# A change to a kernel

A Trainium2 kernel in Tile for eight cores. Each change is traced through the code before it is run; then its result is given, and at the end why.

## The inputs

From the reference program:

~~~python
D_MODEL = 1024
BATCH = 1
SEQ = 256
DEPTH = 1
POOL_WIDTH = D_MODEL // 2
POOL_WINDOWS = (2, 4, 8, 16)
POOL_GROUPS = len(POOL_WINDOWS)
POOL_GROUP_DIM = POOL_WIDTH // POOL_GROUPS
HEAD_DIM = 64
ATTN_WIDTH = D_MODEL - POOL_WIDTH
ATTN_HEADS = ATTN_WIDTH // HEAD_DIM
MIX_WIDTH = POOL_WIDTH + ATTN_WIDTH
MOBA_BLOCK = 256
MOBA_TOPK = 3
Q_CHUNK = 128
ROPE_THETA = 10000.0
MEM_LEN = 256
XATTN_HEADS = 4
XATTN_HEAD_DIM = D_MODEL // XATTN_HEADS
D_FF = 2816
CONV_WIDTH = 3
EPS = 1e-6
kernel_name = 'hybrid_pool_moba_xattn_convffn'
_drawn_inputs = setup_float32
def setup_float32(seed: int = 0) -> dict:
    key = jax.random.key(0)
    ks = jax.random.split(key, 24)
    f32 = jnp.float32
    def nrm(k, shape, scale):
        return jax.random.normal(k, shape, f32) * scale
    def gain(k, shape):
        return 1.0 + 0.1 * jax.random.normal(k, shape, f32)
    L = DEPTH
    return {
        'x': jax.random.normal(ks[0], (BATCH, SEQ, D_MODEL), f32),
        'mem': jax.random.normal(ks[1], (BATCH, MEM_LEN, D_MODEL), f32),
        'norm_mix_g': gain(ks[2], (L, D_MODEL)),
        'w_in': nrm(ks[3], (L, D_MODEL, POOL_WIDTH + 3 * ATTN_WIDTH), D_MODEL ** -0.5),
        'pool_w': nrm(ks[4], (L, POOL_GROUPS, POOL_GROUP_DIM, POOL_GROUP_DIM), POOL_GROUP_DIM ** -0.5),
        'pool_scale': gain(ks[5], (L, POOL_WIDTH)),
        'q_norm_g': gain(ks[6], (L, HEAD_DIM)),
        'k_norm_g': gain(ks[7], (L, HEAD_DIM)),
        'w_out': nrm(ks[8], (L, MIX_WIDTH, D_MODEL), MIX_WIDTH ** -0.5),
        'norm_xattn_g': gain(ks[9], (L, D_MODEL)),
        'norm_mem_g': gain(ks[10], (L, D_MODEL)),
        'w_xq': nrm(ks[11], (L, D_MODEL, D_MODEL), D_MODEL ** -0.5),
        'w_xkv': nrm(ks[12], (L, D_MODEL, 2 * D_MODEL), D_MODEL ** -0.5),
        'xq_norm_g': gain(ks[13], (L, XATTN_HEAD_DIM)),
        'xk_norm_g': gain(ks[14], (L, XATTN_HEAD_DIM)),
        'w_xo': nrm(ks[15], (L, D_MODEL, D_MODEL), D_MODEL ** -0.5),
        'norm_ffn_g': gain(ks[16], (L, D_MODEL)),
        'w_up': nrm(ks[17], (L, D_MODEL, 2 * D_FF), D_MODEL ** -0.5),
        'conv_w': nrm(ks[18], (L, CONV_WIDTH, 2 * D_FF), CONV_WIDTH ** -0.5),
        'conv_b': nrm(ks[19], (L, 2 * D_FF), 0.01),
        'w_down': nrm(ks[20], (L, D_FF, D_MODEL), D_FF ** -0.5),
    }
def setup_float32(seed=0):
    import zlib
    import numpy as np
    out = dict(_drawn_inputs(seed))
    spreads = {}
    factors = {'q_norm_g': 4.457,
     'k_norm_g': 4.672,
     'norm_xattn_g': 5.819,
     'norm_mem_g': 4.079,
     'xq_norm_g': 5.522,
     'xk_norm_g': 5.912,
     'conv_b': 28.457,
     'norm_ffn_g': 2.77}
    for name, (base, spread) in spreads.items():
        noise = np.random.default_rng([zlib.crc32(name.encode()), seed]).standard_normal(out[name].shape)
        drawn = base * np.exp(spread * noise) if base else spread * noise
        out[name] = __import__('jax').numpy.asarray(drawn.astype(out[name].dtype))
    for name, factor in factors.items():
        out[name] = (out[name] * factor).astype(out[name].dtype)
    return out
def setup_inputs():
    return {k: jnp.asarray(v).astype(jnp.bfloat16) for k, v in setup_float32(0).items()}
~~~

## The kernel

This version passes the check below.

~~~python
import ml_dtypes
import numpy as np
import concourse.bass as bass
from concourse import mybir
BF = mybir.dt.bfloat16
HF = mybir.dt.float16
F32 = mybir.dt.float32
AF = mybir.ActivationFunctionType
OP = mybir.AluOpType
AX = mybir.AxisListType
EPS = 1e-6
SHIFT = 1.0 / 16
ALL = ("core_a", "core_b", "hbm")
QUAD = ("core_a", "core_b")
def input_shard_spec():
    return {
        "w_out": (None, None, ALL),
        "w_xo": (None, None, ALL),
        "w_down": (None, None, ALL),
        "w_xq": (None, None, QUAD),
        "norm_xattn_g": (None, ALL),
        "norm_ffn_g": (None, ALL),
    }
def _constants():
    swap = np.zeros((128, 128), np.float32)
    sums = np.zeros((128, 128), np.float32)
    for a in range(2):
        for m in range(64):
            if m < 32:
                swap[64 * a + m + 32, 64 * a + m] = -1.0
            else:
                swap[64 * a + m - 32, 64 * a + m] = 1.0
        sums[64 * a : 64 * a + 64, 64 * a : 64 * a + 64] = 1.0 if a == 0 else 1.0 / 64
    pos = np.arange(256, dtype=np.float32)
    inv = (np.float32(10000.0) ** (-np.arange(32, dtype=np.float32) / np.float32(32))).astype(np.float32)
    ang = (pos[None, :] * inv[np.arange(128) % 32][:, None]).astype(np.float32)
    cs = np.concatenate([np.cos(ang), np.sin(ang)], axis=1)
    t = np.arange(256)
    bands = []
    for w in (2, 4, 8, 16):
        s = t[:, None]
        inside = (s <= t[None, :]) & (s > t[None, :] - w)
        cnt = np.minimum(t + 1, w)[None, :]
        b = inside / cnt - (s == t[None, :])
        bands.append(np.concatenate([b[0:128], b[128:256, 128:256]], axis=1))
    bands = np.stack(bands).astype(np.float32)
    bf = ml_dtypes.bfloat16
    c_b = np.concatenate([swap, sums], axis=1)
    return c_b.astype(bf), cs.astype(np.float16), bands.astype(bf)
def kernel(tc, ins, outs):
    nc = tc.nc
    out = outs[0][0]
    groups = [list(range(8))]
    cb_np, cs_np, band_np = _constants()
    cb_d = nc.inline_tensor(cb_np, name="const_b")
    cs_d = nc.inline_tensor(cs_np, name="cs_c")
    band_d = nc.inline_tensor(band_np, name="band_c")
    sel_d = nc.inline_tensor(np.eye(2, dtype=np.float32), name="sel_c")
    def gate(dma, inst):
        tc.add_manual_dep(
            dma.ins,
            inst.ins.name,
            mybir.DependencyInfo(mybir.DependencyClass.Sync, mybir.DependencyReason.DATA),
            reason="load order",
        )
    with (
        tc.sbuf_pool(name="sb", bufs=1) as sb,
        tc.psum_pool(name="pb", bufs=1) as pb,
        tc.psum_pool(name="pw", bufs=6) as pw,
    ):
        T = lambda name, shape, dt=BF: sb.tile(shape, dt, name=name)
        W = lambda name, shape, dt=F32: pw.tile(shape, dt, name=name, tag="w")
        mix_own = T("mix_own", [128, 256], HF)
        mix_gp, mix_ga = T("mix_gp", [128, 4, 256], HF), T("mix_ga", [128, 4, 256], HF)
        x1_own = [T(f"x1_own{t}", [128, 128], HF) for t in range(2)]
        x1_g = [T(f"x1_g{t}", [128, 8, 128], HF) for t in range(2)]
        s1_own, s1_g = T("s1_own", [128, 2], F32), T("s1_g", [128, 8, 2], F32)
        o_own = [T(f"o_own{a}", [128, 128], HF) for a in range(2)]
        o_g = [T(f"o_g{a}", [128, 8, 128], HF) for a in range(2)]
        x2_own = [T(f"x2_own{t}", [128, 128]) for t in range(2)]
        x2_g = T("x2_g", [128, 2, 8, 128])
        x2n_own = [T(f"x2n_own{t}", [128, 128]) for t in range(2)]
        x2n_g = T("x2n_g", [128, 2, 8, 128])
        s2_own, s2_g = T("s2_own", [128, 2], F32), T("s2_g", [128, 8, 2], F32)
        a_own = [T(f"a_own{j}", [118, 256]) for j in range(2)] + [T(f"a_own2{t}", [118, 128]) for t in range(2)]
        a_g = [T(f"a_g{j}", [118, 8, 256]) for j in range(2)] + [T(f"a_g2{t}", [118, 8, 128]) for t in range(2)]
        y_own = [T(f"y_own{t}", [128, 128]) for t in range(2)]
        y_g = [T(f"y_g{t}", [128, 8, 128]) for t in range(2)]
        shared = [mix_gp, mix_ga, *x1_g, s1_g, *o_g, x2_g, x2n_g, s2_g, *a_g, *y_g]
        x_sb = [T(f"x_sb{t}", [128, 1024]) for t in range(2)]
        m_sb = [T(f"m_sb{t}", [128, 1024]) for t in range(2)]
        cb, cs = T("cb", [128, 256]), T("cs", [128, 512], HF)
        swap, sums = cb[:, 0:128], cb[:, 128:256]
        masks = [T(name, [128, 128]) for name in ("ident", "causal", "causal_t")]
        ident, causal, causal_t = [m[:] for m in masks]
        for m in masks:
            nc.vector.memset(m[:], 0.0)
        for m, op, fill, step in (
            (ident, OP.not_equal, 1.0, -1),
            (causal, OP.is_ge, -1e30, -1),
            (causal_t, OP.is_ge, -1e30, 1),
        ):
            nc.gpsimd.affine_select(
                out=m, in_=m, compare_op=op, fill=fill, base=0, pattern=[[step, 128]], channel_multiplier=-step
            )
        nc.sync.dma_start(out=x_sb[0][:], in_=ins["x"][0, 0:128, :])
        gm, gmem = T("gm", [128, 8]), T("gmem", [128, 8])
        nc.scalar.dma_start(out=gm[:], in_=ins["norm_mix_g"][0].rearrange("(p k) -> p k", k=8))
        nc.scalar.dma_start(out=x_sb[1][:], in_=ins["x"][0, 128:256, :])
        nc.scalar.preload_act_table_set("natural_log_exp_and_others")
        pid = nc.sync.partition_id()
        grp = pid // 2
        ppe = nc.tensor.partition_id()
        half = nc.tensor.snap((ppe % 2) * 64)
        own = nc.tensor.snap(ppe * 128)
        wqk, wvu = T("wqk", [128, 8, 128]), T("wvu", [128, 8, 128])
        w_in = ins["w_in"][0].rearrange("(p k) n -> p k n", k=8)
        def load_in(dst, c0):
            nc.sync.dma_start(out=dst, in_=w_in[:, :, bass.ds(c0, dst.shape[2])])
        load_in(wqk[:, :, 0:64], pid * 64 + 512)
        load_in(wqk[:, :, 64:128], pid * 64 + 1024)
        nc.sync.dma_start(out=cs[:], in_=cs_d[:, :])
        nc.sync.dma_start(out=cb[:], in_=cb_d[:, :])
        load_in(wvu[:, :, 0:64], pid * 64 + 1536)
        load_in(wvu[:, :, 64:128], pid * 64)
        for t in range(2):
            nc.sync.dma_start(out=m_sb[t][:], in_=ins["mem"][0, t * 128 : t * 128 + 128, :])
        band = T("band", [128, 384])
        nc.sync.dma_start(
            out=band[:].unsqueeze(0).rearrange("o p t -> p o t"),
            in_=band_d[bass.ds(grp, 1), :, :].rearrange("o p t -> p o t"),
        )
        wkv = T("wkv", [128, 2, 8, 256])
        w_xkv = ins["w_xkv"][0].rearrange("(p k) n -> p k n", k=8)
        wq = T("wq", [128, 8, 256])
        sel = T("sel", [128, 2], F32)
        crow = T("crow", [8, 352])
        def load_kv(j, ks=slice(0, 8)):
            return [nc.sync.dma_start(out=wkv[:, j, ks], in_=w_xkv[:, ks, bass.ds(grp * 256 + 1024 * j, 256)])]
        def load_q():
            return [nc.sync.dma_start(out=wq[:], in_=ins["w_xq"][0].rearrange("(k p) n -> p k n", k=8))]
        def load_small():
            res = [nc.sync.dma_start(out=sel[:], in_=sel_d[bass.ds(pid % 2, 1), :].to_broadcast([128, 2]))]
            for v in range(2):
                cols = bass.ds(pid * 352 + 2816 * v, 352)
                res.append(nc.sync.dma_start(out=crow[3 * v : 3 * v + 3], in_=ins["conv_w"][0][:, cols]))
                res.append(nc.sync.dma_start(out=crow[6 + v : 7 + v], in_=ins["conv_b"][:, cols]))
            return res
        pool_w = T("pool_w", [128, 4, 128])
        nc.sync.dma_start(out=pool_w[:], in_=ins["pool_w"][0].rearrange("g (e j) c -> (g e) j c", j=4))
        wo_p, wo = T("wo_p", [128, 4, 128]), T("wo", [128, 8, 128])
        w_out = ins["w_out"][0]
        nc.sync.dma_start(out=wo_p[:], in_=w_out[0:512, :].rearrange("(g p) n -> p g n", g=4))
        load_kv(0)
        nc.sync.dma_start(out=wo[:, 4:8], in_=w_out[512:1024, :].rearrange("(q a) n -> q a n", a=4))
        load_small()
        gqk = T("gqk", [128, 1])
        pscale = T("pscale", [128, 4])
        g_x, g_f = T("g_x", [128, 1]), T("g_f", [128, 1])
        gxq, gxk = T("gxq", [128, 2]), T("gxk", [128, 2])
        gp = nc.gpsimd
        gp.dma_start(out=gqk[0:64], in_=ins["q_norm_g"][0].unsqueeze(1))
        gp.dma_start(out=gqk[64:128], in_=ins["k_norm_g"][0].unsqueeze(1))
        gp.dma_start(out=gmem[:], in_=ins["norm_mem_g"][0].rearrange("(p k) -> p k", k=8))
        gp.dma_start(out=pscale[:], in_=ins["pool_scale"][0].rearrange("(g p) -> p g", g=4))
        wxo = T("wxo", [128, 4, 2, 128])
        wu = T("wu", [128, 8 * 704 + 32])
        wd = T("wd", [118, 8, 3, 128])
        def load_xo():
            return [
                nc.sync.dma_start(
                    out=wxo[:].rearrange("p h a n -> p h (a n)"),
                    in_=ins["w_xo"][0].rearrange("(h p a) n -> p h (a n)", h=4, a=2),
                )
            ]
        def load_up(k0, k1, vs=(0, 1)):
            w_up = ins["w_up"][0].rearrange("(k p) n -> p k n", k=8)
            return [
                nc.sync.dma_start(
                    out=wu[:, k0 * 704 : k1 * 704].rearrange("p (k n) -> p k n", n=704)[:, :, v * 352 : v * 352 + 352],
                    in_=w_up[:, k0:k1, bass.ds(pid * 352 + 2816 * v, 352)],
                )
                for v in vs
            ]
        def load_down():
            w_dn = ins["w_down"][0].rearrange("(R q) n -> q R n", R=8)
            rows = ins["w_down"][0].rearrange("(R q) n -> R (q n)", R=8)
            res = []
            for h in range(2):
                res.append(
                    nc.sync.dma_start(
                        out=wd[0:117, 4 * h : 4 * h + 4].rearrange("p R j n -> p R (j n)"),
                        in_=rows[4 * h : 4 * h + 4, 0 : 351 * 128].rearrange("R (p m) -> p R m", p=117),
                    )
                )
            res.append(nc.sync.dma_start(out=wd[117:118, :, 0, :], in_=w_dn[351:352]))
            return res
        V, A, PE = nc.vector, nc.scalar, nc.tensor
        warm = T("warm", [128, 512])
        V.memset(warm[:], 0.0)
        ident_h, ident_f = T("ident_h", [128, 128], HF), T("ident_f", [128, 128], F32)
        pve = nc.vector.partition_id()
        half_v = nc.vector.snap((pve % 2) * 64)
        ones_c, ones_q = T("ones_c", [128, 1]), T("ones_q", [128, 1])
        ones_b, ones_k = T("ones_b", [128, 64]), T("ones_k", [128, 128])
        V.memset(ones_c[:], 1.0 / 1024)
        V.memset(ones_q[:], 1.0 / 256)
        V.memset(ones_b[:], 1.0)
        eps_c = T("eps_c", [128, 1], F32)
        V.memset(eps_c[:], EPS / 1024)
        eps_s = T("eps_s", [128, 1], F32)
        V.memset(eps_s[:], EPS * SHIFT * SHIFT)
        V.memset(ones_k[:], 1.0 / 256)
        uu = T("uu", [118, 6, 258])
        V.memset(uu[:, :, 0:2], 0.0)
        V.memset(wu[:, 8 * 704 :], 0.0)
        for buf in a_own[1:]:
            V.memset(buf[96:118], 0.0)
        with (
            tc.collective(replica_groups=groups, shared_outs=[b[:] for b in shared], sems=19) as cc,
            tc.manual_schedule(
                engines={mybir.EngineType.PE, mybir.EngineType.Activation, mybir.EngineType.DVE, mybir.EngineType.Pool}
            ),
        ):
            sems = list(cc.sems)
            PACK = "R (a p) f -> S (R p) a f"
            def send(dst, src, pattern="R p f -> S p R f", **sizes):
                s = sems.pop(0)
                n = cc.remote_dma_broadcast_einops(dst, src, remote_sem=s, repeat=pattern, sizes=sizes or None)
                cc.wait_inc(s, n, acquire=[dst])
            heat = pb.tile([128, 512], F32, name="heat")
            def keep_warm(n, dst=heat):
                for _ in range(n):
                    PE.matmul(dst[:], lhsT=warm[:, 0:128], rhs=warm[:], start=True, stop=True)
            junk, junk_v = T("junk", [128, 1024]), T("junk_v", [128, 1024])
            F = lambda name, shape: T(name, shape, F32)
            kw = dict(start=False, skip_group_check=True)
            acc = dict(stop=False, skip_group_check=True)
            first = dict(start=True, skip_group_check=True)
            tl = [slice(0, 128), slice(128, 256)]
            V.tensor_copy(junk_v[:, 0:64], warm[:, bass.ds(half_v, 64)])
            keep_warm(4)
            PE.matmul(heat[:], lhsT=warm[:, bass.ds(half, 128)], rhs=warm[:], start=True, stop=True)
            pa, pv, msx, rx = F("pa", [128, 2]), F("pv", [128, 2]), F("msx", [128, 2]), F("rx", [128, 2])
            gmf, gmemf, gqkf = F("gmf", [128, 8]), F("gmemf", [128, 8]), F("gqkf", [128, 1])
            ex2 = T("ex2", [128, 2, 2])
            gp.tensor_copy(gqkf[:], gqk[:])
            def squares_act(t):
                A.activation(junk[:, 0:512], x_sb[t][:, 0:512], AF.Square, accum_out=pa[:, t : t + 1])
            def squares_vector(t):
                V.scalar_tensor_tensor(
                    out=junk_v[:, 0:512],
                    in0=x_sb[t][:, 512:1024],
                    scalar=1.0 / 1024,
                    in1=x_sb[t][:, 512:1024],
                    op0=OP.mult,
                    op1=OP.mult,
                    accum_out=pv[:, t : t + 1],
                )
            def mean_square(t):
                c = slice(t, t + 1)
                V.scalar_tensor_tensor(
                    out=msx[:, c], in0=pa[:, c], scalar=1.0 / 1024, in1=pv[:, c], op0=OP.mult, op1=OP.add
                )
            def scaled_eps(t):
                for a, f in enumerate((64.0 * EPS * SHIFT * SHIFT, EPS * SHIFT * SHIFT)):
                    V.tensor_scalar(
                        ex2[:, t, a : a + 1], msx[:, t : t + 1], f, f * EPS, op0=OP.mult, op1=OP.add
                    )
            squares_act(0)
            squares_vector(0)
            V.tensor_scalar(gmf[:], gm[:], SHIFT, None, op0=OP.mult)
            xT = T("xT", [128, 8, 256], HF)
            tps = {}
            for t in range(2):
                tps[t] = [W("tp", [128, 4, 128], BF) for _ in range(2)]
                order = [(1, k - 4, k) for k in range(4, 8)] + [(0, k, k) for k in range(4)]
                for h, i, k in order:
                    PE.transpose(tps[t][h][:, i], x_sb[t][:].rearrange("q (p k) -> q k p", k=8)[:, k, :], ident)
            pr = {}
            for t in range(2):
                V.tensor_tensor(
                    out=xT[:, 0:4, tl[t]],
                    in0=tps[t][0][:],
                    in1=gmf[:, 0:4].unsqueeze(2).to_broadcast([128, 4, 128]),
                    op=OP.mult,
                )
                for k in range(4, 8):
                    A.activation(xT[:, k, tl[t]], tps[t][1][:, k - 4], AF.Copy, scale=gmf[:, k : k + 1])
                if t == 0:
                    squares_vector(1)
                pr[t] = W("pr", [128, 128])
                for i, k in enumerate((4, 5, 6, 0, 1, 2, 3, 7) if t == 0 else (4, 5, 6, 0, 1, 2, 3, 7)):
                    PE.matmul(pr[t][:], lhsT=wqk[:, k], rhs=xT[:, k, tl[t]], start=i == 0, stop=i == 7)
            squares_act(1)
            x12w = pb.tile([128, 512], F32, name="x12")
            x12 = [x12w[:, 0:128], heat[:, 0:128]]
            vu = x12
            def vu_matmuls(t, ks=range(8)):
                for k in ks:
                    PE.matmul(vu[t][:, 0:128], lhsT=xT[:, k, tl[t]], rhs=wvu[:, k], start=k == 0, stop=k == 7)
            sq, fq = T("sq", [128, 256]), F("fq", [64, 2, 256])
            t1, t2 = T("t1", [128, 256], HF), T("t2", [128, 256], HF)
            qkT = T("qkT", [64, 2, 256], HF)
            st, ro = {}, {}
            def stats_matmuls(t):
                st[t] = W("st", [64, 2, 128])
                for a in range(2):
                    PE.matmul(st[t][:, a], lhsT=sums[:, a * 64 : a * 64 + 64], rhs=sq[:, tl[t]], start=a == 0, **acc)
            def eps_matmuls(t):
                for a in range(2):
                    PE.matmul(st[t][:, a], lhsT=ex2[:, t, a : a + 1].to_broadcast([128, 64]), rhs=ident, stop=True, **kw)
            def rope(t, i):
                dst, off = ((t1, 0), (t2, 256))[i]
                V.scalar_tensor_tensor(
                    out=dst[:, tl[t]],
                    in0=pr[t][:],
                    scalar=gqkf[:],
                    in1=cs[:, off + t * 128 : off + t * 128 + 128],
                    op0=OP.mult,
                    op1=OP.mult,
                )
            rope(0, 0)
            rope(0, 1)
            for t in range(2):
                mean_square(t)
            for t in (1, 0):
                scaled_eps(t)
            A.activation(sq[:, tl[1]], pr[1][:], AF.Square)
            A.activation(sq[:, tl[0]], pr[0][:], AF.Square)
            sc, scr, sc2 = F("sc", [128, 2]), T("scr", [128, 2]), F("sc2", [128, 2])
            A.activation(rx[:], msx[:], AF.Ln, scale=SHIFT * SHIFT, bias=eps_s[:])
            A.activation(sc[:], msx[:], AF.Ln, bias=1.0)
            A.activation(rx[:], rx[:], AF.Exp, scale=-0.5)
            rope(1, 0)
            rope(1, 1)
            s_q, s_k, ov = {}, {}, {}
            for t in (1, 0):
                stats_matmuls(t)
                eps_matmuls(t)
                A.activation(fq[:, :, tl[t]], st[t][:], AF.Ln)
            for t in (1, 0):
                A.activation(fq[:, :, tl[t]], fq[:, :, tl[t]], AF.Exp, scale=-0.5)
            for t in range(2):
                ro[t] = W("ro", [64, 2, 128])
                for i, (mat, src) in enumerate(((ident, t1), (swap, t2))):
                    for a in range(2):
                        PE.matmul(
                            ro[t][:, a],
                            lhsT=mat[:, a * 64 : a * 64 + 64],
                            rhs=src[:, tl[t]],
                            start=a == 0 and i == 0,
                            stop=i == 1,
                            skip_group_check=True,
                        )
            vu_matmuls(0)
            for t in range(2):
                n = 128 * t
                s_q[t], s_k[t] = W("s_q", [128, n + 128]), W("s_k", [128, n + 128])
                PE.matmul(s_q[t][:, n : n + 128], lhsT=ident, rhs=causal, stop=False, **first)
                PE.matmul(s_k[t][:, n : n + 128], lhsT=ident, rhs=causal_t, stop=False, **first)
            vu_matmuls(1, range(5))
            mT = T("mT", [128, 8, 256], HF)
            def memory(k0, k1):
                tile = W("mtp", [128, k1 - k0, 256], BF)
                for k in range(k0, k1):
                    for t in range(2):
                        PE.transpose(
                            tile[:, k - k0, tl[t]], m_sb[t][:].rearrange("q (p k) -> q k p", k=8)[:, k, :], ident
                        )
                return tile
            def memory_gains(tile, i0, i1, k0):
                V.tensor_tensor(
                    out=mT[:, k0 + i0 : k0 + i1],
                    in0=tile[:, i0:i1],
                    in1=gmemf[:, k0 + i0 : k0 + i1].unsqueeze(2).to_broadcast([128, i1 - i0, 256]),
                    op=OP.mult,
                )
            vs, ub = T("vs", [128, 2, 64], HF), T("ub", [128, 2, 64], HF)
            nb = [T(f"nb{t}", [128, 1]) for t in range(2)]
            pT = T("pT", [128, 384])
            for t in (1, 0):
                V.tensor_tensor(out=qkT[:, :, tl[t]], in0=ro[t][:], in1=fq[:, :, tl[t]], op=OP.mult)
            for t in range(2):
                c, n = tl[t], 128 * t
                PE.matmul(s_q[t][:], lhsT=qkT[:, 0, c], rhs=qkT[:, 1, 0 : n + 128], stop=True, **kw)
                for j in range(t + 1):
                    PE.matmul(s_k[t][:, tl[j]], lhsT=qkT[:, 1, tl[j]], rhs=qkT[:, 0, c], stop=False, **kw)
                V.reduce_max(nb[t][:], s_q[t][:], axis=AX.X, negate=True)
            vu_matmuls(1, range(5, 8))
            mtp = {}
            A.activation(scr[:], sc[:], AF.Exp, scale=-0.5)
            def vu_scale(t):
                for dst, src in (
                    (
                        vs[:, t].rearrange("p (j e) -> p e j", j=4),
                        vu[t][:, 0:64].rearrange("p (e j) -> p e j", j=4),
                    ),
                    (
                        ub[:, t].rearrange("p (j e) -> p e j", j=4),
                        vu[t][:, 64:128].rearrange("p (e j) -> p e j", j=4),
                    ),
                ):
                    if t == 0:
                        A.activation(dst, src, AF.Copy, scale=rx[:, t : t + 1])
                    else:
                        V.tensor_scalar(dst, src, rx[:, t : t + 1], None, op0=OP.mult)
            ssm, msm, rm = F("ssm", [128, 2]), F("msm", [128, 2]), F("rm", [128, 2])
            vu_scale(0)
            A.activation(junk[:], m_sb[0][:], AF.Square, accum_out=ssm[:, 0:1])
            for t in range(2):
                for j in range(t + 1):
                    PE.matmul(s_k[t][:, tl[j]], lhsT=nb[t][:].to_broadcast([128, 128]), rhs=ident, stop=True, **kw)
                if t == 0:
                    mtp[0] = memory(0, 2)
                A.activation(pT[:, 128 * t : 256 * t + 128], s_k[t][:], AF.Exp)
            vu_scale(1)
            gp.tensor_scalar(gmemf[:], gmem[:], SHIFT, None, op0=OP.mult)
            gp.tensor_copy(ident_h[:], ident)
            gp.dma_start(out=g_x[:], in_=ins["norm_xattn_g"][0].unsqueeze(1))
            gp.dma_start(out=gxq[:], in_=ins["xq_norm_g"][0].rearrange("(p k) -> p k", k=2))
            gp.dma_start(out=gxk[:], in_=ins["xk_norm_g"][0].rearrange("(p k) -> p k", k=2))
            wops = T("wops", [128, 4, 128], HF)
            gp.tensor_tensor(
                out=wops[:], in0=wo_p[:], in1=pscale[:].unsqueeze(2).to_broadcast([128, 4, 128]), op=OP.mult
            )
            pwp = W("pwp", [128, 4, 128], BF)
            for j in range(4):
                PE.transpose(pwp[:, j], pool_w[:, j], ident)
            rec = F("rec", [128, 256])
            for t in range(2):
                if t == 1:
                    pd = heat[0:64, 0:256]
                    PE.matmul(pd, lhsT=ub[:, 0], rhs=band[:, 0:256], stop=False, **first)
                    PE.matmul(pd[:, 128:256], lhsT=ub[:, 1], rhs=band[:, 256:384], stop=True, **kw)
                ov[t] = [W("ov", [128, 128]) for _ in range(2)]
                for i in (1, 0):
                    for j in range(t + 1):
                        PE.matmul(
                            ov[t][i][64:128],
                            lhsT=vs[:, j] if i == 0 else ones_b[:],
                            rhs=pT[:, 128 * (t + j) : 128 * (t + j) + 128],
                            start=j == 0,
                            stop=j == t,
                            skip_group_check=True,
                        )
            mtp[2] = memory(2, 4)
            mtp[4] = memory(4, 8)
            pv_ev = V.tensor_copy(mix_own[0:64], pd)
            pws = T("pws", [128, 4, 128])
            V.tensor_copy(pws[:], pwp[:])
            send(mix_gp[:], mix_own[0:64], PACK, a=4)
            for t in range(2):
                c = tl[t]
                A.activation(rec[64:128, c], ov[t][1][64:128], AF.Ln)
            for t in range(2):
                PE.matmul(x12[t], lhsT=x_sb[t][:, bass.ds(own, 128)], rhs=ident, stop=False, **first)
            scb = F("scb", [128, 2, 128])
            scp = x12w[:, 256:512].rearrange("p (t n) -> p t n", t=2)
            for t in range(2):
                PE.matmul(
                    scp[:, t], lhsT=scr[:, t : t + 1].to_broadcast([128, 128]), rhs=ident, stop=True, **kw
                )
            sch, scp2 = F("sch", [128, 2]), x12w[:, 128:130]
            for t in range(2):
                for h in range(2):
                    PE.matmul(
                        scp2[64 * t : 64 * t + 64, h : h + 1],
                        lhsT=ident[:, 64 * h : 64 * h + 64],
                        rhs=scr[:, t : t + 1],
                        stop=True,
                        **kw,
                    )
            wmp = W("wmp", [128, 4, 128])
            for j in range(4):
                for g in range(4):
                    rows = slice(32 * g, 32 * g + 32)
                    PE.matmul(
                        wmp[rows, j],
                        lhsT=pws[:, j, rows],
                        rhs=wops[:, g],
                        start=j == 0,
                        stop=True,
                        skip_group_check=True,
                    )
            for t in range(2):
                c = tl[t]
                A.activation(rec[64:128, c], rec[64:128, c], AF.Exp, scale=-1.0)
                ev = V.tensor_tensor(out=mix_own[64:128, c], in0=ov[t][0][64:128], in1=rec[64:128, c], op=OP.mult)
            for d in load_q() + load_kv(1, slice(0, 2)):
                gate(d, ev)
            send(mix_ga[:], mix_own[64:128], PACK, a=4)
            A.copy(scb[:], scp)
            memory_gains(mtp[0], 0, 1, 0)
            memory_gains(mtp[0], 1, 2, 0)
            memory_gains(mtp[2], 0, 2, 2)
            memory_gains(mtp[4], 0, 2, 4)
            A.copy(wo[:, 0:4], wmp[:])
            A.activation(junk[:], m_sb[1][:], AF.Square, accum_out=ssm[:, 1:2])
            for k in (6, 7):
                A.activation(mT[:, k], mtp[4][:, k - 4], AF.Copy, scale=gmemf[:, k : k + 1])
            kp = [W("kp", [128, 256]) for _ in range(2)]
            def keys(a, ks):
                for k in ks:
                    PE.matmul(
                        kp[a][:],
                        lhsT=wkv[:, 0, k].rearrange("p (d a) -> p a d", a=2)[:, a, :],
                        rhs=mT[:, k],
                        start=k == 0,
                        stop=k == 7,
                    )
            for a in range(2):
                keys(a, range(2))
            exb = T("exb", [128, 2])
            gxx = F("gxx", [128, 2])
            V.scalar_tensor_tensor(out=gxx[:], in0=gxq[:], scalar=1.0 / 16, in1=gxk[:], op0=OP.mult, op1=OP.mult)
            sq1 = T("sq1", [128, 2, 2, 64])
            kg = T("kg", [128, 2, 256], HF)
            for t in range(2):
                for i, src in ((4, mix_ga), (0, mix_gp)):
                    for a in range(4):
                        PE.matmul(x12[t], lhsT=wo[:, i + a], rhs=src[:, a, tl[t]], stop=i + a == 3, **kw)
                ev1 = V.scalar_tensor_tensor(
                    out=x1_own[t][:], in0=x12[t], scalar=g_x[:], in1=scb[:, t], op0=OP.mult, op1=OP.mult
                )
                send(x1_g[t][:], x1_own[t][:])
                A.activation(sq1[:, :, t], x12[t].rearrange("p (h j) -> p h j", h=2), AF.Square)
            for d in load_kv(1, slice(2, 4)) + load_kv(1, slice(4, 8)):
                gate(d, ev1)
            keys(0, range(2, 8))
            keys(1, range(2, 4))
            st1 = W("st1", [128, 2])
            for t in range(2):
                PE.matmul(st1[:, t : t + 1], lhsT=sq1[:, t].rearrange("p t j -> p (t j)"), rhs=ones_c[:], start=True, stop=True)
            keys(1, range(4, 8))
            ev = V.tensor_copy(s1_own[:], st1[:])
            for d in load_xo() + load_up(0, 4) + load_up(4, 8, (0,)):
                gate(d, ev)
            send(s1_g[:], s1_own[:])
            gp.dma_start(out=g_f[:], in_=ins["norm_ffn_g"][0].unsqueeze(1))
            V.tensor_scalar(msm[:], ssm[:, 0:2], 1.0 / 1024, EPS, op0=OP.mult, op1=OP.add)
            V.tensor_scalar(exb[:], msm[:], EPS * SHIFT * SHIFT, None, op0=OP.mult)
            cwf = T("cwf", [118, 3, 8], F32)
            kst = W("kst", [128, 256])
            for t in range(2):
                PE.matmul(
                    kst[:, tl[t]],
                    lhsT=exb[:, t : t + 1].to_broadcast([128, 128]),
                    rhs=ident,
                    start=t == 0,
                    stop=False,
                    skip_group_check=True,
                )
            ksq, kf = T("ksq", [128, 2, 256]), F("kf", [128, 256])
            A.activation(ksq[:, 0], kp[0][:], AF.Square)
            x1_h = [T(f"x1_h{t}", [128, 8, 64], HF) for t in range(2)]
            V.tensor_copy(x1_h[0][:], x1_g[0][:, :, bass.ds(half_v, 64)])
            V.tensor_scalar(kg[:, 0], kp[0][:], gxx[:, 0:1], None, op0=OP.mult)
            V.tensor_copy(x1_h[1][:], x1_g[1][:, :, bass.ds(half_v, 64)])
            V.tensor_copy(sch[:], scp2)
            V.scalar_tensor_tensor(out=sc2[:], in0=sch[:], scalar=EPS, in1=sch[:], op0=OP.mult, op1=OP.mult)
            V.tensor_tensor(out=sc2[:], in0=sc2[:], in1=sel[:], op=OP.mult)
            for a in range(1, 2):
                A.activation(ksq[:, a], kp[a][:], AF.Square)
                if a == 1:
                    A.activation(kg[:, a], kp[a][:], AF.Copy, scale=gxx[:, a : a + 1])
            vps = []
            def values(t, ks, cols=slice(0, 256)):
                if ks[0] == 0:
                    vps.append(W("vp", [128, cols.stop - cols.start]))
                for k in ks:
                    PE.matmul(vps[-1][:], lhsT=mT[:, k, tl[t]], rhs=wkv[:, 1, k, cols], start=k == 0, stop=k == 7)
            qp = [W("qp", [128, 128]) for _ in range(2)]
            def queries(a, t):
                for R in range(8):
                    PE.matmul(
                        qp[a][:, 64 * t : 64 * t + 64],
                        lhsT=wq[:, R].rearrange("p (d a) -> p a d", a=2)[:, a, :],
                        rhs=x1_h[t][:, R],
                        start=R == 0 and t == 0,
                        stop=R == 7,
                        skip_group_check=True,
                    )
            for a in range(2):
                PE.matmul(kst[:], lhsT=ones_k[:], rhs=ksq[:, a], stop=a == 1, **kw)
                queries(a, 0)
            for a in range(2):
                queries(a, 1)
            values(0, range(2))
            A.activation(kf[:], kst[:], AF.Ln)
            A.activation(kf[:], kf[:], AF.Exp, scale=-0.5)
            r1, e1 = F("r1", [128, 2]), F("e1", [128, 1])
            vb = T("vb", [128, 2, 256], HF)
            qT, sqx = T("qT", [128, 2, 128], HF), T("sqx", [128, 2, 128])
            for a in range(2):
                V.tensor_copy(qT[:, a], qp[a][:])
                if a == 0:
                    V.reduce_sum(r1[:], s1_g[:].rearrange("p R t -> p t R"), axis=AX.X)
            sx = W("sx", [128, 256])
            for a in range(2):
                nc.tensor.matmul(sx[:], lhsT=qT[:, a], rhs=kg[:, a], start=a == 0, stop=a == 1)
                if a == 0:
                    values(0, range(2, 3))
            V.tensor_tensor(out=sqx[:, 0], in0=qT[:, 0], in1=qT[:, 0], op=OP.mult)
            V.scalar_tensor_tensor(out=r1[:], in0=r1[:], scalar=EPS, in1=sc2[:], op0=OP.add, op1=OP.mult)
            V.tensor_tensor(out=sqx[:, 1], in0=qT[:, 1], in1=qT[:, 1], op=OP.mult)
            V.reduce_sum(e1[:], r1[:], axis=AX.X)
            values(0, range(3, 4))
            stq = W("stq", [128, 1])
            for a in range(2):
                nc.tensor.matmul(stq[:], lhsT=sqx[:, a], rhs=ones_q[:], start=a == 0, stop=a == 1)
            values(0, range(4, 8))
            for t in range(2):
                values(1, range(8), tl[t])
            ax = F("ax", [128, 1])
            A.activation(ax[:], stq[:], AF.Ln, bias=e1[:])
            A.activation(ax[:], ax[:], AF.Exp, scale=-0.5)
            A.activation(rm[:], msm[:], AF.Ln, scale=SHIFT * SHIFT)
            A.activation(rm[:], rm[:], AF.Exp, scale=-0.5)
            rq, smx = T("rq", [128, 1], HF), F("smx", [128, 1])
            mxx, ss = F("mxx", [128, 1]), F("ss", [128, 256])
            V.tensor_tensor_reduce(
                out=ss[:],
                in0=sx[:],
                in1=kf[:],
                scale=1.0,
                scalar=-3.0e38,
                op0=OP.mult,
                op1=OP.max,
                accum_out=mxx[:],
            )
            V.scalar_tensor_tensor(out=mxx[:], in0=mxx[:], scalar=-1.0, in1=ax[:], op0=OP.mult, op1=OP.mult)
            px = T("px", [128, 256], HF)
            A.activation(px[:], ss[:], AF.Exp, bias=mxx[:], scale=ax[:], accum_out=smx[:])
            V.tensor_scalar(vb[:, 0], vps[0][:], rm[:, 0:1], None, op0=OP.mult)
            with nc.allow_low_precision(reason='eleven bits, as the weights'):
                V.reciprocal(rq[:], smx[:])
            pxT = T("pxT", [128, 2, 128], HF)
            pxp = [W("pxp", [128, 128]) for _ in range(2)]
            for t in range(2):
                PE.matmul(pxp[t][:], lhsT=px[:, tl[t]], rhs=ident_h[:], start=True, stop=True)
            rqp = W("rqp", [128, 128])
            PE.matmul(rqp[:], lhsT=rq[:].to_broadcast([128, 128]), rhs=ident_h[:], start=True, stop=True)
            A.activation(vb[:, 1, 0:128], vps[1][:], AF.Copy, scale=rm[:, 1:2])
            V.tensor_scalar(vb[:, 1, 128:256], vps[2][:], rm[:, 1:2], None, op0=OP.mult)
            for t in range(2):
                A.copy(pxT[:, t], pxp[t][:])
            rsm = F("rsm", [128, 128])
            V.tensor_copy(rsm[:], rqp[:])
            ox = [W("ox", [128, 128]) for _ in range(2)]
            for t in range(2):
                for a in range(2):
                    nc.tensor.matmul(
                        ox[a][:],
                        lhsT=vb[:, t].rearrange("q (d a) -> q a d", a=2)[:, a, :],
                        rhs=pxT[:, t],
                        start=t == 0,
                        stop=t == 1,
                    )
            for a in range(2):
                oev = V.tensor_tensor(out=o_own[a][:], in0=ox[a][:], in1=rsm[:], op=OP.mult)
                send(o_g[a][:], o_own[a][:])
            for d in load_up(4, 8, (1,)):
                gate(d, oev)
            ctp = W("ctp", [118, 3, 8], BF)
            for j in range(3):
                n = 118 if j == 0 else 117
                PE.transpose(ctp[0:n, j], crow[:, j:352:3], ident[0:8, 0:8])
            hot = W("hot", [128, 512])
            keep_warm(5, hot)
            g_ff = F("g_ff", [128, 1])
            V.tensor_copy(g_ff[:], g_f[:])
            V.tensor_copy(cwf[0:117], ctp[0:117])
            V.tensor_copy(cwf[0:118, 0], ctp[0:118, 0])
            dg = T("dg", [118, 3, 6, 128])
            for j in range(3):
                n = 118 if j == 0 else 117
                for i in range(6):
                    if j == 0 or (j == 1 and i >= 3):
                        continue
                    if i % 3 < 2:
                        V.tensor_scalar(dg[0:n, j, i], ident[0:n], cwf[0:n, j, i : i + 1], None, op0=OP.mult)
                    else:
                        A.activation(dg[0:n, j, i], ident[0:n], AF.Copy, scale=cwf[0:n, j, i : i + 1])
            for a in range(2):
                for t in range(2):
                    for h in range(4):
                        PE.matmul(
                            x12[t], lhsT=wxo[:, h, a], rhs=o_g[a][:, 2 * h : 2 * h + 2, 64 * t : 64 * t + 64], stop=h == 3 and a == 1, **kw
                        )
            sq2 = T("sq2", [128, 256])
            x2b, x2gh = T("x2b", [128, 256], HF), T("x2gh", [128, 256], HF)
            V.tensor_scalar(x2_own[0][:], x12[0], g_ff[:], None, op0=OP.mult)
            send(x2_g[:, 0], x2_own[0][:])
            for t in (1, 0):
                A.activation(sq2[:, tl[t]], x12[t], AF.Square)
            V.tensor_scalar(x2_own[1][:], x12[1], g_ff[:], None, op0=OP.mult)
            keep_warm(2, hot)
            st2 = W("st2", [128, 2])
            for t in range(2):
                PE.matmul(st2[:, t : t + 1], lhsT=sq2[:, tl[t]], rhs=ones_c[:], start=True, stop=True)
            ev = V.tensor_copy(s2_own[:], st2[:])
            for d in load_down():
                gate(d, ev)
            send(s2_g[:], s2_own[:])
            send(x2_g[:, 1], x2_own[1][:])
            keep_warm(2, hot)
            for t in range(2):
                A.copy(x2b[:, tl[t]], x12[t])
            gp.tensor_scalar(x2gh[:], x2b[:], g_ff[:], None, op0=OP.mult)
            sizes = (118, 118, 117, 117, 117, 117)
            ups, cvs = {}, {}
            yp = x12
            for t in range(2):
                PE.matmul(yp[t], lhsT=x2b[:, tl[t]], rhs=ident_h[:], stop=False, **first)
            rb = T("rb", [128, 256], F32)
            def up_matmuls(i, t=None, ks=range(8)):
                j, v = i // 2, i % 2
                u = (i, t) if i == 5 else i
                if u not in ups:
                    ups[u] = W("up", [128, 128 if i == 5 else 256])
                for k in ks:
                    c0 = k * 704 + v * 352 + j
                    PE.matmul(
                        ups[u][:] if t is None or i == 5 else ups[u][:, tl[t]],
                        lhsT=wu[:, c0 : c0 + 382 : 3],
                        rhs=(x2n_g if i > 3 else x2_g)[:, slice(0, 2) if t is None else t, k],
                        start=k == 0,
                        stop=k == 7,
                    )
            def evac_up(i):
                n = sizes[i]
                V.tensor_tensor(out=uu[0:n, i, 2:258], in0=ups[i][0:n], in1=rb[0:n], op=OP.mult)
            def conv(i, t0=0, t1=256):
                j, v, n = i // 2, i % 2, sizes[i]
                cvs[i, t0] = W("c", [128, t1 - t0])
                for a in range(3):
                    PE.matmul(
                        cvs[i, t0][:],
                        lhsT=dg[0:n, j, 3 * v + a],
                        rhs=uu[0:n, i, t0 + a : t1 + a],
                        start=a == 0,
                        stop=a == 2,
                    )
            def conv_taps(i, order, first, last):
                j, v, n = i // 2, i % 2, sizes[i]
                cs_ = [T(f"c{i}{a}", [118, 256], HF) for a in range(3)]
                cvs[i, 0] = cs_[first[0]]
                tap = lambda a: cwf[0:n, j, 3 * v + a : 3 * v + a + 1]
                for eng, a in order:
                    src = uu[0:n, i, a : a + 256]
                    if eng is A:
                        A.activation(cs_[a][0:n], src, AF.Copy, scale=tap(a))
                    elif a == 0 and v == 1:
                        eng.tensor_scalar(cs_[a][0:n], src, tap(a), cwf[0:n, j, 7:8], op0=OP.mult, op1=OP.add)
                    else:
                        eng.tensor_scalar(cs_[a][0:n], src, tap(a), None, op0=OP.mult)
                d = cs_[first[0]]
                return [
                    lambda a=a: V.tensor_tensor(out=d[0:n], in0=d[0:n], in1=cs_[a][0:n], op=OP.add)
                    for a in (first[1], last)
                ]
            sg = {}
            def silu(j, t0=0, t1=256):
                n = sizes[2 * j]
                sg[j, t0] = T(f"sg{j}{t0}", [118, t1 - t0])
                A.activation(sg[j, t0][0:n], cvs[2 * j, t0][0:n], AF.Silu, bias=cwf[0:n, j, 6:7])
            def glu(j, piece, t0=0):
                n = sizes[2 * j]
                if j < 2:
                    V.tensor_tensor(out=a_own[piece][0:n], in0=cvs[2 * j + 1, 0][0:n], in1=sg[j, 0][0:n], op=OP.mult)
                else:
                    V.scalar_tensor_tensor(
                        out=a_own[piece][0:n],
                        in0=cvs[2 * j + 1, t0][0:n],
                        scalar=cwf[0:n, j, 7:8],
                        in1=sg[j, t0][0:n],
                        op0=OP.add,
                        op1=OP.mult,
                    )
                send(a_g[piece][:], a_own[piece][:])
            def down(j, t, Rs=range(8)):
                n = sizes[2 * j]
                for R in Rs:
                    PE.matmul(
                        yp[t],
                        lhsT=a_g[2 + t][0:n, R] if j == 2 else a_g[j][0:n, R, tl[t]],
                        rhs=wd[0:n, R, j],
                        stop=j == 2 and R == 7,
                        **kw,
                    )
            up_matmuls(0, 0)
            r2, rh = F("r2", [128, 2]), T("rh", [128, 2], HF)
            V.reduce_sum(r2[:], s2_g[:].rearrange("p R t -> p t R"), axis=AX.X)
            A.activation(r2[:], r2[:], AF.Ln, scale=1.0 / 1024, bias=eps_c[:])
            A.activation(rh[:], r2[:], AF.Exp, scale=-0.5)
            A.preload_act_table(AF.Silu)
            up_matmuls(1, 0, range(5))
            rbp = W("rbp", [128, 256])
            for t in range(2):
                PE.matmul(
                    rbp[:, tl[t]], lhsT=rh[:, t : t + 1].to_broadcast([128, 128]), rhs=ident_h[:], start=True, stop=True
                )
            up_matmuls(1, 0, range(5, 8))
            up_matmuls(0, 1)
            up_matmuls(1, 1)
            for t in range(2):
                V.tensor_scalar(rb[:, tl[t]], rbp[:, tl[t]], 1.0 / 32, None, op0=OP.mult)
            for t in range(2):
                gp.tensor_tensor(out=x2n_own[t][:], in0=x2gh[:, tl[t]], in1=rb[:, tl[t]], op=OP.mult)
                send(x2n_g[:, t], x2n_own[t][:])
            evac_up(0)
            evac_up(1)
            add0 = conv_taps(0, ((V, 1), (V, 0), (A, 2)), (1, 2), 0)
            add1 = conv_taps(1, ((gp, 0), (A, 1), (A, 2)), (1, 0), 2)
            up_matmuls(2)
            up_matmuls(3)
            add0[0]()
            evac_up(2)
            add1[0]()
            add0[1]()
            silu(0)
            add1[1]()
            evac_up(3)
            glu(0, 0)
            conv(2)
            add3 = conv_taps(3, ((V, 1), (V, 0), (A, 2)), (1, 2), 0)
            silu(1)
            add3[0]()
            add3[1]()
            glu(1, 1)
            up_matmuls(4)
            A.copy(uu[0:117, 4, 2:258], ups[4][0:117])
            up_matmuls(5, 0)
            A.copy(uu[0:117, 5, 2:130], ups[5, 0][0:117])
            up_matmuls(5, 1)
            V.tensor_copy(uu[0:117, 5, 130:258], ups[5, 1][0:117])
            for t in range(2):
                conv(4, 128 * t, 128 * t + 128)
            for t in range(2):
                conv(5, 128 * t, 128 * t + 128)
            for t in range(2):
                silu(2, 128 * t, 128 * t + 128)
                glu(2, 2 + t, 128 * t)
            down(0, 0)
            down(0, 1)
            down(1, 0)
            for t in range(2):
                if t == 0:
                    down(1, 1, range(3))
                else:
                    down(1, 1, range(3, 8))
                down(2, t)
                A.copy(y_own[t][:], yp[t])
                for p in (slice(0, 128),) if t == 0 else (slice(0, 96), slice(96, 128)):
                    send(y_g[t][p], y_own[t][p])
                    nc.sync.dma_start(
                        out=out[t * 128 + p.start : t * 128 + p.stop, :],
                        in_=y_g[t][p].rearrange("p R n -> p (R n)"),
                    )
~~~

## The check

Each version is built for the chip and then run in the instruction-level simulator with its race detector on. The run must end, and the outputs must be finite and agree with the reference within bounds. A version can fail by a data race, a semaphore race, a deadlock, NaN or inf, wrong values, a read of memory that it has not written, or a refusal by the build. The simulator fills memory that was never written with NaN and refuses most reads of bytes that still belong to an earlier tile. Tile gives a tile its slot at its first write; tiles of one tag take their slots in the order in which the code first writes them, while other ready work may be reordered; a deadlock over slots is found when the kernel is built.

## Change 1, to the kernel above

~~~diff
--- before.py
+++ after.py
@@ -676,7 +676,7 @@
             for j in range(3):
                 n = 118 if j == 0 else 117
                 for i in range(6):
-                    if j == 0 or (j == 1 and i >= 3):
+                    if j < 2:
                         continue
                     if i % 3 < 2:
                         V.tensor_scalar(dg[0:n, j, i], ident[0:n], cwf[0:n, j, i : i + 1], None, op0=OP.mult)
@@ -817,14 +817,26 @@
             up_matmuls(3)
             add0[0]()
             evac_up(2)
+            c2 = [T(f"c2{a}", [118, 256], HF) for a in range(2)]
+            cvs[2, 0] = c2[0]
+            A.activation(c2[0][0:117], uu[0:117, 2, 2:258], AF.Copy, scale=cwf[0:117, 1, 2:3])
+            gp.tensor_scalar(c2[1][0:117], uu[0:117, 2, 0:256], cwf[0:117, 1, 0:1], None, op0=OP.mult)
+            gp.scalar_tensor_tensor(
+                out=c2[1][0:117],
+                in0=uu[0:117, 2, 1:257],
+                scalar=cwf[0:117, 1, 1:2],
+                in1=c2[1][0:117],
+                op0=OP.mult,
+                op1=OP.add,
+            )
             add1[0]()
             add0[1]()
             silu(0)
             add1[1]()
             evac_up(3)
             glu(0, 0)
-            conv(2)
             add3 = conv_taps(3, ((V, 1), (V, 0), (A, 2)), (1, 2), 0)
+            V.tensor_tensor(out=c2[0][0:117], in0=c2[0][0:117], in1=c2[1][0:117], op=OP.add)
             silu(1)
             add3[0]()
             add3[1]()
@@ -847,9 +859,9 @@
             down(1, 0)
             for t in range(2):
                 if t == 0:
-                    down(1, 1, range(3))
+                    down(1, 1, range(6))
                 else:
-                    down(1, 1, range(3, 8))
+                    down(1, 1, range(6, 8))
                 down(2, t)
                 A.copy(y_own[t][:], yp[t])
                 for p in (slice(0, 128),) if t == 0 else (slice(0, 96), slice(96, 128)):
~~~

### Trace

1. The hunks, in order.
- Hunk 1: the diagonal builder skips `j < 2`, so only `dg[:, 2, 0..5]` is written. The slices `dg[:, 1, 0..2]` lose their writers on DVE and ScalarE.
- Hunk 2a: two SBUF tiles are added in pool `sb`, named `c20` and `c21`, each `[118, 256]` fp16. `cvs[2, 0]` becomes `c2[0]`. One ScalarE Copy and two Pool instructions read `uu[0:117, 2]` and `cwf[0:117, 1, 0..2]`.
- Hunk 2b: `conv(2)` goes, with its three matmuls and one PSUM tile of tag "w". A DVE add into `c2[0]` follows the line that makes `add3`.
- Hunk 3: `down(1, 1, ...)` is split 6+2 where it was 3+5. It touches `yp[1]`, which is `heat[:, 0:128]`, and `a_g[1]`, `wd`.

2. Hunk 1. Does a remaining reader use `dg` at j = 0 or 1? The only reader is `conv`, with `lhsT=dg[0:n, j, 3 * v + a]`. The calls left are `conv(4, ...)` and `conv(5, ...)`, where j = 2, v = 0 and 1, so indices 0..5 at j = 2. The loop still writes those for n = 117: i = 0, 1, 3, 4 on DVE and i = 2, 5 on ScalarE. `sizes[4]` and `sizes[5]` are 117, so rows match. No unwritten read is left.

3. Names. `conv_taps` names its tiles `c{i}{a}` and is called with i = 0, 1, 3: c00..c02, c10..c12, c30..c32. The new names c20 and c21 are free, so in this `bufs=1` pool no earlier tile has to be released for them. Growth is 512 + 512 bytes per partition; the large tiles (the gathers near 40 KiB, `wu` 11 KiB, `wkv` 8 KiB, `x_sb` and `m_sb` 8 KiB, `wd` 6 KiB) leave the sum far below the roughly 208 KiB the Trainium skill's SBUF page gives as usable.

4. Arithmetic of piece 2. The old `conv(2)` had j = 1, v = 0: the sum over a of `cwf[:, 1, a]` times `uu[:, 2, a : a + 256]`.
- Tap 2: `uu[0:117, 2, 2:258]` with `cwf[0:117, 1, 2:3]`, into `c2[0]`.
- Tap 0: `uu[0:117, 2, 0:256]` with `cwf[0:117, 1, 0:1]`, into `c2[1]`.
- Tap 1: `(in0 mult scalar) add in1`, with `uu[0:117, 2, 1:257]`, `cwf[0:117, 1, 1:2]` and `in1=c2[1]`.

The DVE add puts the three taps in `c2[0]`. At t = 0, taps 0 and 1 read columns 0 and 1, zeroed by `V.memset(uu[:, :, 0:2], 0.0)`; at t = 255 the columns are 255, 256, 257, and 257 is the last column that `evac_up(2)` writes. `silu(1)` adds the bias itself through `bias=cwf[0:n, j, 6:7]`, so no bias is missing or doubled. The indices agree with the removed convolution.

5. Is fp16 too coarse or too small in range? The intermediates round to eleven bits, finer than the bf16 diagonal weights that `conv(2)` used, though the sum is now rounded between taps. `uu` is the normalised up projection with gains near 2.77, and the weights have scale 3 to the power -0.5, so magnitudes are tens at most, far below fp16's top. The loss is smaller than the bf16 rounding of `sg` and `a_own` after it.

6. Operands of the new Pool instructions. `uu`, `cwf`, `c2[1]` are all SBUF, so the skill's PSUM page, which bars GpSimd from PSUM, is not offended. All start at partition 0. The pointer scalar is fp32 `[117, 1]`, like the one in `gp.tensor_scalar(x2gh[:], x2b[:], g_ff[:], ...)`. The Trainium skill does not say whether GpSimd has the scalar-tensor-tensor form; it does describe GpSimd as running two-input elementwise work through two read FIFOs. This stays the one open operand question.

7. In-place use of `c21`. The second Pool instruction reads and writes the same bytes at equal element positions, so nothing is overwritten before its own element is read. Could one Q7 core read what another has yet to write? The skill's GPSIMD page warns of that when partitions belong to a different core. Here both instructions start at partition 0, so core k rereads its own partitions 16k..16k+15; Tile also tracks the read-after-write on `c21` and sets the waits it needs.

8. First writes of what is read. `cwf[0:117]` is written by `V.tensor_copy(cwf[0:117], ctp[0:117])`, rows 0..116 for all three j. `uu[0:117, 2, 2:258]` comes from `evac_up(2)`, placed immediately above the new block. `c2[0]` rows 0:117 are written by ScalarE before the DVE add, and `silu(1)` reads rows `0:n` with n = 117. Row 117 of neither tile is read.

9. Does the order on the engines form a cycle?
- ScalarE: c02, c11, c12, new c20, `silu(0)`, c32, `silu(1)`.
- DVE: c01, c00, `add0[0]`, `evac_up(2)`, `add1[0]`, `add0[1]`, `add1[1]`, `evac_up(3)`, `glu(0, 0)`, c31, c30, new add, `add3[0]`, `add3[1]`, `glu(1, 1)`.
- Pool: x2n pieces, c10, new c21 twice.

c20 waits for `evac_up(2)`, which stands after `add0[0]`; that needs c02, which ScalarE has already done. `silu(0)` needs `add0[1]`, which needs nothing after c20. `glu(0, 0)` needs `silu(0)`. The new add needs c20 and Pool's c21, and Pool's c21 needs only `evac_up(2)`. `silu(1)` waits for the new add, which does not need `silu(1)`. Every edge points backwards in code order.

10. Sends. Pool's new instructions come after the two `send(x2n_g...)` calls and before `send(a_g[0]...)`. The existing c10 already stands on that queue after the x2n sends, and the new work requires no remote data beyond what `evac_up(2)` needs, so no cross-core wait is closed into a loop. The number and order of `send` calls are unchanged, so the semaphores popped from `sems` are the same.

11. PSUM tag "w". First-write order at the end becomes up0, up1, rbp, up2, up3, up4, up5 first half, up5 second half, then four "c" tiles. Six slots: up5's first half may need up0's, freed by `evac_up(0)`; its second half may need up1's. The last `conv(5, 128, 256)` may need up4's, released by `A.copy(uu[0:117, 4, 2:258], ...)`, which follows `silu(1)` on ScalarE and so follows only earlier work. One tile fewer does not make any release wait on a later write.

12. Removed waits on PE. `conv(2)` had made PE wait for `evac_up(2)`; later PE work needs its own facts: `up_matmuls(4)` reads `x2n_g`, acquired by its `wait_inc`, and `down` reads `a_g`, acquired likewise. Tile derives each wait from accesses, so none depended on the removed one.

13. Hunk 3. For t = 0: R = 0..5 into `yp[1]`, then `down(2, 0)`; for t = 1: R = 6, 7, then `down(2, 1)`. All eight R values appear once. `stop` is set only at j = 2, R = 7, and `start=False` throughout, so the seeded sums stay. ScalarE reading `yp[0]` sits in bank `x12w` while PE writes `heat`, another bank. `a_g[1]` is already awaited by `down(1, 0)`.

14. Weighing. No certain fault was found. The riskiest new access is Pool's in-place instruction on `c21`, closed by matching partitions and by the tracked dependency in `in1=c2[1][0:117]`; the remaining doubt is whether the build takes that form on Pool. The forecast is a pass.

Verdict before the run: it passes the check (chance of passing: 83 in 100).

### Result

The version was refused by the build.

~~~text
ValueError: I-864: Engine Pool is invalid for TensorScalarPtr instruction. Must be DVE. A scalar_tensor_tensor runs only on the Vector engine (DVE), and the compiler refuses the program. Use nc.vector.scalar_tensor_tensor
~~~

## Trying a fix

The message refuses a `TensorScalarPtr` instruction on Pool and says that a `scalar_tensor_tensor` runs only on DVE. Hunk 2a of the change brings the only such call on Pool: `gp.scalar_tensor_tensor(` with `out=c2[1][0:117]`, where `gp` is `nc.gpsimd`. Steps 6 and 14 left exactly this form as an open question and forecast a pass. Every other printed `scalar_tensor_tensor` is already issued through `V`. The repair can supply tap 1 plus tap 0 on an engine that has the form. Moving this one call to `V` does so without a new tile or a new rounding. The two single-tap products stay on ScalarE and Pool, and the convolution stays off TensorE, as the change intended.

~~~diff
--- before.py
+++ after.py
@@ -822,5 +822,5 @@
             A.activation(c2[0][0:117], uu[0:117, 2, 2:258], AF.Copy, scale=cwf[0:117, 1, 2:3])
             gp.tensor_scalar(c2[1][0:117], uu[0:117, 2, 0:256], cwf[0:117, 1, 0:1], None, op0=OP.mult)
-            gp.scalar_tensor_tensor(
+            V.scalar_tensor_tensor(
                 out=c2[1][0:117],
                 in0=uu[0:117, 2, 1:257],
~~~

No `scalar_tensor_tensor` is left on Pool. DVE now waits, after `evac_up(2)`, for Pool's tap 0, which needs only `evac_up(2)` and earlier Pool work, so no cycle forms. Tile tracks the accesses to `c2[1]`, both inputs start at partition 0, and SBUF use is unchanged. The remaining risk is a second fault that the refusal hid, in the fp16 bounds or in the PSUM order without `conv(2)`; neither looks likely. Chance of passing: 92 in 100.

The patched version passed the check.

The run confirms that the moved call builds and passes; it was not run on a chip. The patch cures the fault and keeps the change, but tap 1 is no longer on Pool. Hunks 1 and 3 were not run alone. The forecast says that tap 0 "needs only `evac_up(2)` and earlier Pool work"; it also reads `cwf`, written earlier by `V.tensor_copy(cwf[0:117], ctp[0:117])`. No cycle follows.

## Why change 1 failed

The rule comes from the build's message: this instruction form is accepted on one engine, whatever the memories, shapes and indices of its operands. Before the change, every such call in the kernel was on `V`, and `gp` had forms that the build takes there, such as `gp.tensor_scalar` with a pointer scalar.

On a chip. The build refuses this version, so no program exists and nothing reaches a chip.

The trace in hindsight. Step 6 named the deciding question but left it open, and step 14 went wrong: it called Pool's in-place access the riskiest point and forecast a pass. Step 6 compared the pointer scalar with `gp.tensor_scalar(x2gh[:], ...)`, a different instruction, so the likeness showed nothing about the new form. The printed code held a hint: every `scalar_tensor_tensor` in the passing kernel is on `V`, while `gp` does copies, `tensor_scalar`, `tensor_tensor`, `affine_select` and DMAs. That pattern is no proof.

Step 9's "Every edge points backwards" could not be tested while the build refused the program. The patched version built and passed, with tap 1 on DVE instead of Pool, so it supports the step for the edges that both versions share. The step's "Pool's c21 needs only `evac_up(2)`" is too narrow, since both c21 instructions also read `cwf`; that edge points backwards too. Step 11 says that the last `conv(5, 128, 256)` may need up4's slot. Recounted over up0, up1, rbp, up2, up3, up4, two up5 halves and four "c" tiles with six slots, the twelfth tile meets the sixth, which is up4, so that stands.

To carry over. When a change moves arithmetic to another engine, check each instruction form against that engine, not only its operands: `scalar_tensor_tensor` is refused on Pool, while `tensor_scalar` with a pointer scalar is accepted there.
